# A change to a kernel

A Trainium2 kernel in raw Bass. Each change is traced through the code before it is run; then its result is given, and at the end why.

## The inputs

From the reference program:

~~~python
D_MODEL = 2048
BATCH = 1
SEQ = 256
DEPTH = 1
DN_HEADS = 8
DN_DK = 128
DN_DV = 128
CONV_W = 4
RET_HEADS = 8
RET_DK = 64
RET_DV = 128
CHUNK = 64
ROPE_BASE = 10000.0
N_KEYS = 128
N_EXPERTS = N_KEYS * N_KEYS
PK_HEADS = 8
PK_DQ = 256
PK_TOPK = 16
TOK_BLOCK = 128
PLE_DIM = 256
EPS = 1e-6
DN_QK = DN_HEADS * DN_DK
DN_V = DN_HEADS * DN_DV
CONV_CH = 2 * DN_QK + DN_V
RET_QK = RET_HEADS * RET_DK
RET_V = RET_HEADS * RET_DV
D_MIX = DN_V + RET_V
SPLIT_SIZES = (CONV_CH, DN_V, DN_HEADS, DN_HEADS, RET_QK, RET_QK, RET_V, RET_V)
IN_COLS = CONV_CH + DN_V + 2 * DN_HEADS + 2 * RET_QK + 2 * RET_V
kernel_name = "hybrid_deltanet_retention_peer_block"
_drawn_inputs = setup_inputs
def setup_inputs(seed: int = 0) -> dict:
    key = jax.random.key(seed)
    ks = jax.random.split(key, 24)
    f32 = jnp.float32
    def nrm(k, shape, scale):
        return jax.random.normal(k, shape, f32) * scale
    def gain(k, shape):
        return 1.0 + 0.02 * jax.random.normal(k, shape, f32)
    L = DEPTH
    x = nrm(ks[0], (BATCH, SEQ, D_MODEL), 1.0)
    p = nrm(ks[1], (L, BATCH, SEQ, PLE_DIM), 1.0)
    positions = (jax.random.randint(ks[2], (BATCH, 1), 0, 1024, dtype=jnp.int32)
                 + jnp.arange(SEQ, dtype=jnp.int32)[None, :])
    norm_mix = gain(ks[3], (L, D_MODEL))
    w_in = nrm(ks[4], (L, D_MODEL, IN_COLS), D_MODEL ** -0.5)
    conv_w = nrm(ks[5], (L, CONV_CH, CONV_W), CONV_W ** -0.5)
    a_log = jnp.log(jax.random.uniform(ks[6], (L, DN_HEADS), f32, 1.0, 16.0))
    dt = jnp.exp(jax.random.uniform(ks[7], (L, DN_HEADS), f32, math.log(1e-3), math.log(1e-1)))
    dt_bias = dt + jnp.log(-jnp.expm1(-dt))
    dn_norm = gain(ks[8], (L, DN_DV))
    ret_gn_w = gain(ks[9], (L, RET_V))
    ret_gn_b = nrm(ks[10], (L, RET_V), 0.02)
    w_out = nrm(ks[11], (L, D_MIX, D_MODEL), D_MIX ** -0.5)
    norm_ffn = gain(ks[12], (L, D_MODEL))
    w_pq = nrm(ks[13], (L, D_MODEL, PK_HEADS * PK_DQ), D_MODEL ** -0.5)
    sub_keys = nrm(ks[14], (L, PK_HEADS, 2, N_KEYS, PK_DQ // 2), (PK_DQ // 2) ** -0.5)
    expert_u = nrm(ks[15], (L, N_EXPERTS, D_MODEL), D_MODEL ** -0.5)
    expert_v = nrm(ks[16], (L, N_EXPERTS, D_MODEL), PK_HEADS ** -0.5)
    norm_ple = gain(ks[17], (L, D_MODEL))
    w_ple_gate = nrm(ks[18], (L, D_MODEL, D_MODEL), D_MODEL ** -0.5)
    w_ple_proj = nrm(ks[19], (L, PLE_DIM, D_MODEL), PLE_DIM ** -0.5)
    norm_final = gain(ks[20], (D_MODEL,))
    return {"x": x, "p": p, "positions": positions, "norm_mix": norm_mix, "w_in": w_in,
            "conv_w": conv_w, "a_log": a_log, "dt_bias": dt_bias, "dn_norm": dn_norm,
            "ret_gn_w": ret_gn_w, "ret_gn_b": ret_gn_b, "w_out": w_out, "norm_ffn": norm_ffn,
            "w_pq": w_pq, "sub_keys": sub_keys, "expert_u": expert_u, "expert_v": expert_v,
            "norm_ple": norm_ple, "w_ple_gate": w_ple_gate, "w_ple_proj": w_ple_proj,
            "norm_final": norm_final}
def setup_inputs(seed=0):
    import zlib
    import numpy as np
    out = dict(_drawn_inputs(seed))
    spreads = {}
    factors = {'dn_norm': 11.183,
     'ret_gn_w': 11.174,
     'ret_gn_b': 11.436,
     'norm_ffn': 7.489,
     'norm_ple': 64.0,
     'norm_final': 8.27}
    for name, (base, spread) in spreads.items():
        noise = np.random.default_rng([zlib.crc32(name.encode()), seed]).standard_normal(out[name].shape)
        drawn = base * np.exp(spread * noise) if base else spread * noise
        out[name] = __import__('jax').numpy.asarray(drawn.astype(out[name].dtype))
    for name, factor in factors.items():
        out[name] = (out[name] * factor).astype(out[name].dtype)
    return out
~~~

## The kernel

This version passes the check below. Parts that the changes do not touch are left out, as marked.

~~~python
from contextlib import ExitStack
import numpy as np
import concourse.bass as bass
from concourse import mybir
F32 = mybir.dt.float32
F32R = mybir.dt.float32r
BF16 = mybir.dt.bfloat16
I32 = mybir.dt.int32
U32 = mybir.dt.uint32
ALU = mybir.AluOpType
ACT = mybir.ActivationFunctionType
AX_X = mybir.AxisListType.X
ds = bass.ds
P = 128
SEQ = 256
TB = SEQ // P
D = 2048
# ... lines 18 to 21 left out
CONV_CH = 3 * DN_HEADS * DK
CONV_W = 4
N_KEYS = 128
PK_HEADS = 8
TOPK = 16
# ... lines 27 to 32 left out
WEIGH_UNITS = 2
WEIGHINGS = TB * PK_HEADS // WEIGH_UNITS
GATE_TILES = 4
WEIGH_TILES = WEIGH_UNITS * UNIT_TILES + GATE_TILES
WEIGH_ROUNDS = WEIGH_TILES // 4
LAST_WEIGH = WEIGH_TILES * (WEIGHINGS - 1) + GATE_TILES
SPREAD = 512
G_CHUNKS = 4
G_BLOCKS = N_KEYS // G_CHUNKS
# ... lines 42 to 49 left out
U_BANK = 6
TILE = 1024
RAW = 4
# ... lines 53 to 57 left out
T_ROW = 2 * IN_CHUNKS
FEW = 32
MANY = SEQ - FEW
FEW_GROUPS = P // FEW
FEW_STEPS = PK_HEADS * TOPK // FEW_GROUPS
# ... lines 63 to 68 stand in the diff
PQ_CHUNKS = PK_HEADS * 2
T_U = T_PQ + 2 * PQ_CHUNKS
CHUNKS = N_KEYS
T_V = T_U + 2 * CHUNKS
T_PLE = T_V + 2 * CHUNKS
T_GATE = T_PLE + 4
T_END = T_GATE + 8 * D // 512
TAKEN_OUT = IN_CHUNKS + ROW_GROUPS + D // 512 - 1
# ... lines 77 to 80 left out
C_TOKEN = 257
C_KEEP = 259
# ... lines 83 to 87 left out
def shape_consts():
    i = np.arange(P)
    keep = np.zeros((P, C_KEEP), np.float32)
# ... lines 91 to 110 left out
def build(nc, x, w_in_cols, w_in_rows, w_ab, w_out, w_pq, expert_u, u_table, v_table, w_gate, w_ple, p_t,
          positions, norm_ffn, keep_c, mix_c, norm_cols, conv_cols, sub_keys_t, ab_cols, dn_norm, ret_gn_w,
          ret_gn_b, norm_final, out, h_spill, gate_map, few_picks, few_scales):
    with ExitStack() as ctx:
        def sb(name, shape, dt=F32):
            return ctx.enter_context(nc.sbuf_tensor(name, shape, dt))
        def sem(name):
            return ctx.enter_context(nc.semaphore(name))
# ... lines 119 to 124 left out
        pre = sb("pre", [P, 2, MANY])
        stage = sb("stage", [P, 2, 2 * SEQ], F32R)
        few_pick = sb("few_pick", [P, 3, FEW_STEPS], U32)
        few_index, few_gate = few_pick[:, 0:2], few_pick[:, 2].bitcast(F32)
        few_act = sb("few_act", [P, FEW_STEPS])
        keep = sb("keep", [P, C_KEEP])
        ncol = sb("ncol", [P, 3, DC])
        gate_in_sb = sb("gate_in_sb", [P, 2, G_CHUNKS * SEQ])
# ... lines 133 to 137 left out
        few_stat = sb("few_stat", [P, 1])
        ps = ctx.enter_context(nc.psum_tensor("ps", [P, 8, 512], F32))
# ... lines 140 to 146 left out
        gates_out = small[:, 1536:1792].rearrange("p (u r) -> p u r", u=16)
        zeros = stage[:, 1, :].bitcast(F32)
        ids = small[:, 0:2 * P].bitcast(U32).rearrange("p (q u r) -> p q u r", q=2, u=PK_HEADS)
        stages = [stage[:, 0, 0:2 * MANY], stage[:, 1, 0:2 * MANY], act_pair[:, 0, 0:2 * MANY], act_pair[:, 1, 0:2 * MANY]]
        def region(start, *shape):
            n = int(np.prod(shape))
            v = arena[:, start:start + n]
            if len(shape) == 1:
                return v
            names = "abcd"[:len(shape)]
            return v.rearrange("p (" + " ".join(names) + ") -> p " + " ".join(names),
                               **dict(zip(names[1:], shape[1:])))
# ... lines 159 to 169 left out
        pos_i = region(24160, SEQ).bitcast(I32)
        mixc = region(24448, C_MIX)
        mixed = region(28672, TB, D)
        weights_landed = [sem(f"weights_landed{i}") for i in range(RAW)]
        hi_ready, lo_ready = sem("hi_ready"), sem("lo_ready")
        hi_used, lo_used = sem("hi_used"), sem("lo_used")
        held = {e: sem(f"held_{e}") for e in ("act", "dve", "pool")}
        x_landed, keep_landed, conv_landed, consts_landed = ([sem(f"x_landed{b}") for b in range(TB)], sem("keep_landed"),
                                                             sem("conv_landed"), sem("consts_landed"))
        ones_ready = sem("ones_ready")
        def few_slot(n, q):
# ... lines 181 to 187 stand in the diff
        def load_tile(sp, n, slot, src, first=False):
            if not first:
                sp.wait_ge(lo_ready, n - RAW + 1)
            sp.dma_start(raw[:, slot, :], src).then_inc(weights_landed[slot], 16)
        def round_tile(act, n, slot, use, turn, first=False):
            act.wait_ge(weights_landed[slot], 16 * turn + 16)
            if not first:
                act.wait_ge(hi_used, n - SPLIT + 1)
                act.wait_ge(lo_ready, n - SPLIT + 1)
            act.activation(hi[:, use, :], raw[:, slot, :], ACT.Copy).then_inc(hi_ready, 1)
        def rest_tile(dve, n, slot, use, first=False):
            dve.wait_ge(hi_ready, n + 1)
            if not first:
                dve.wait_ge(lo_used, n - SPLIT + 1)
            dve.tensor_tensor(lo[:, use, :], raw[:, slot, :], hi[:, use, :].bitcast(F32),
                              ALU.subtract).then_inc(lo_ready, 1)
        def tile_at(base, i, per, k):
            assert base % RAW == 0 and per % RAW == 0
            return (base + k + per * i, (base + k) % RAW, (base + k) % SPLIT,
                    (base + k) // RAW + (per // RAW) * i)
        def pair_tile(pe, n, use, k, out_ap, turn=None, tokens=SEQ):
# ... lines 209 to 222 left out
            mm.then_inc(lo_used, 1)
        def both_halves(bank):
            return ps[:, bank, :].rearrange("p (h t) -> p t h", h=2)
        def row_tile(pe, n, use, k, outs, last=7, turn=None, first_d=0):
# ... lines 227 to 241 left out
            mm.then_inc(lo_used, 1)
# ... lines 243 to 259 left out
        def dve_scale(dve, n, parts, summed):
# ... lines 261 to 266 left out
            dve.tensor_scalar(stat[:, 10:12], sums, 1.0 / D, EPS, ALU.mult, ALU.add).then_inc(mean_ready, 1)
# ... lines 268 to 359 left out
        end_dec = gate_t[:, 120:128]
        o_stat = gate_t[:, 128:176].rearrange("p (s g) -> p s g", s=3)
        ret_stat = gate_t[:, 176:176 + 64].rearrange("p (s b h) -> p s b h", s=4, b=2)
        g_end = gate_t[:, 240:248]
# ... lines 364 to 370 stand in the diff
        key_top, key_index = region(28160, 2, TOPK), region(28192, 2, TOPK).bitcast(U32)
        key_index_f = region(28224, 2, TOPK)
        best, best_index = region(28256, TOPK), region(28272, TOPK).bitcast(U32)
        best_index_f, ranks_f = region(28288, TOPK), region(28320, 2, TOPK)
        best_all = region(22528, 16, TOPK)
        picks_all = region(22784, 2, 16, TOPK)
        gates3, place_f = region(23296, 16, TOPK), region(23600, WEIGH_UNITS, TOPK)
        gate_sum = region(23552, 16)
# ... lines 379 to 384 stand in the diff
        selector_few = region(16384, P)
        ids_f = region(23600 + 64, 2, PK_HEADS, TOPK)
        ple = region(12288, TB, D)
        p_rows = region(4096, 2, SEQ)
        gate_sig = region(17408, 2, TB, 512)
        final_w = region(20480, D)
        final = region(24576, TB, D)
# ... lines 392 to 397 stand in the diff
        h_back, p_landed, final_landed = sem("h_back"), sem("p_landed"), sem("final_landed")
        sigmoid_ready, out_ready, out_stored = (sem("sigmoid_ready"), [sem(f"out_ready{b}") for b in range(TB)],
                                                sem("out_stored"))
        p_hi_ready, p_lo_ready, weighted, scale_ready = (sem("p_hi_ready"), sem("p_lo_ready"), sem("weighted"),
                                                         sem("scale_ready"))
        gate_scale_ready = sem("gate_scale_ready")
        few_scaled, ids_ready, few_written, few_read = (sem("few_scaled"), sem("ids_ready"), sem("few_written"),
                                                        sem("few_read"))
        few_rows_in, x_few_ready, few_landed = sem("few_rows_in"), sem("x_few_ready"), [sem(f"few_landed{b}") for b in range(FEW_SLOTS)]
        scales_written = sem("scales_written")
        few_done, few_pre, few_gelu = sem("few_done"), sem("few_pre"), sem("few_gelu")
        v_taken, rows_done, selector_few_ready = sem("v_taken"), sem("rows_done"), sem("selector_few_ready")
        psg = ps[:].rearrange("p b (j n) -> p b j n", j=4)
        ps2 = ps[:].rearrange("p (b c) n -> p b (c n)", c=2)
# ... lines 412 to 443 left out
        def take_ple(dve, g):
            dve.wait_ge(lo_used, T_PLE + g + 1)
            dve.tensor_copy(ple[:, :, 512 * g:512 * (g + 1)],
                            ps[:, 2 - 2 * (g % 2):4 - 2 * (g % 2), :]).then_inc(taken, 1)
        def score_bank(q, tb):
            return 2 + 2 * (q % 2) + tb
# ... lines 450 to 453 left out
        def _(sp):
            for tb in range(TB):
                sp.dma_start(xh[:, tb], x[tb * P:(tb + 1) * P, :]).then_inc(x_landed[tb], 16)
            sp.dma_start(keep[:], keep_c).then_inc(keep_landed, 16)
# ... lines 458 to 461 left out
            def stream(base, source, start, stop):
                with sp.Fori(start, stop) as i:
                    for k in range(RAW):
                        n, slot, _, _ = tile_at(base, i, RAW, k)
# ... lines 466 to 469 left out
            sp.dma_start(gate_map.rearrange("(p a f) o -> p a (f o)", p=P, f=SPREAD),
                         zeros.unsqueeze(1).broadcast_to([P, CHUNKS * MANY // SPREAD, SPREAD])).then_inc(map_cleared, 16)
# ... lines 472 to 475 left out
            def load_map(j, buf):
                sp.dma_start(gate_in_sb[:, buf, 0:G_CHUNKS * MANY], map_blocks[ds(j, 1)].rearrange("a p f -> (a p) f")
                             ).then_inc(map_landed[buf], 16)
            v_tiles = v_table.rearrange("(p c) (h f) -> h c p f", c=CHUNKS, h=2)
            def value_block(j, half=0, moved=0):
                for k in range(RAW):
                    n, slot, _, _ = tile_at(T_V + CHUNKS * half, j, RAW, k)
                    load_tile(sp, n, slot, v_tiles[half][ds((j + moved) * RAW + k, 1)].rearrange("a p f -> (a p) f"))
            for tb in range(TB):
                sp.wait_ge(gates_placed[tb], 16 * PK_HEADS * TOPK)
            sp.wait_ge(few_written, 16 * 2)
            for buf in range(2):
                load_map(buf, buf)
            with sp.Fori(0, G_BLOCKS // 2 - 1) as m:
                for buf in range(2):
                    value_block(2 * m + buf)
                    sp.wait_ge(gated, 2 * m + buf + 1)
# ... lines 493 to 505 left out
        def _(act):
# ... lines 507 to 517 left out
            def silu_chunk(c, parity):
                hold(act, "act", convolved, c + 1)
                act.activation(qkv[:, ds(c, 1), :], conv_y[:, parity:parity + 1, :], ACT.Silu).then_inc(silu_done, 1)
# ... lines 521 to 536 left out
            act.dma_start(mixed[:, 0, 0:1024], ret_gn_w.partition_broadcast(P)).then_inc(consts_landed, 16)
            act.dma_start(mixed[:, 1, 0:1024], ret_gn_b.partition_broadcast(P)).then_inc(consts_landed, 16)
            act.dma_start(pos_i, positions.partition_broadcast(P)).then_inc(consts_landed, 16)
# ... lines 540 to 543 left out
            act.activation(ab_part(0), ab_w[:, 0:8], ACT.Copy).then_inc(ab_hi_ready, 1)
# ... lines 545 to 547 left out
            act.activation(ab_part(0), ab_w[:, 8:16], ACT.Copy).then_inc(ab_hi_ready, 1)
# ... lines 549 to 567 left out
            with act.Fori(0, 8) as p:
                for k in range(4):
# ... lines 570 to 573 left out
                    if k == 2:
                        act.wait_ge(qk_summed, p + 1)
                        act.activation(roots, ps[:, 5, :], ACT.Sqrt, bias=eps_c).then_inc(qk_root, 1)
# ... lines 577 to 590 left out
            def k_to_rows(b):
                for g in range(2):
                    act.wait_ge(kv_turned, 4 * b + 2 * g + 1)
                    act.activation(k_row[:, 2 * b + g], psg[:, 2 * g], ACT.Copy).then_inc(k_rows, 1)
            k_to_rows(0)
            for tb in range(TB):
                act.wait_ge(ret_out, tb + 1)
                act.activation(mixed[:, tb, 1024:2048], ps2[:, 2 + tb], ACT.Copy).then_inc(ret_copied, 1)
# ... lines 599 to 603 left out
            def copy_inner(level):
                for g in range(4):
                    act.wait_ge(inner_done, 4 * level + g - 3)
                    act.activation(inner[:, g], psg[:, g], ACT.Copy).then_inc(inner_copied, 1)
# ... lines 608 to 619 left out
            for g in range(2):
                act.wait_ge(state_done, g + 1)
                act.activation(state[:, g], psg[:, 4 + g], ACT.Copy).then_inc(state_copied, 1)
# ... lines 623 to 645 left out
            def square_group(g, before):
                act.wait_ge(taken, before + g + 1)
# ... lines 648 to 653 left out
            for tb in range(TB):
# ... lines 655 to 659 left out
                act.activation(stat[:, 12 + tb:13 + tb], stat[:, 4 * tb + 3:4 * tb + 4], ACT.Sqrt,
                               bias=stat[:, 10 + tb:11 + tb], scale=1.0 / D).then_inc(query_root, 1)
            act.dma_start(h_spill.rearrange("(b p) d -> p b d", p=P), xh).then_inc(h_spilled, 16)
            act_turn(act, 2, 1)
            act.wait_ge(few_scaled, TB)
            act.dma_start(few_scales, stat[FEW_FROM:P, 15:16]).then_inc(scales_written, 16)
            for k in range(2, 4):
                round_tile(act, *tile_at(T_PQ, 0, 4, k))
# ... lines 668 to 674 stand in the diff
                    round_tile(act, *tile_at(T_PQ, i, 4, k))
                    if k == 1 and i >= 3 and i % 2 == 1:
                        copy_scores(i // 2 - 1)
            act.wait_ge(h_spilled, 16)
            act.sem_inc(expert_bank, 2)
# ... lines 680 to 728 stand in the diff
                    hold(act, "act", lo_used, T_V + v - 3)
                act.activation(stages[c][:, 0:MANY].unsqueeze(1), experts[:, ds(4 * r + c, 1), :],
                               ACT.Copy).then_inc(stage_hi_ready, 1)
            def value_round(half, i, here, following, first=False):
# ... lines 733 to 738 stand in the diff
                        stage_chunk(v + AHEAD, here, c + AHEAD)
                    elif following is not None:
                        if half == 0 and c == 4 - AHEAD and i is not G_BLOCKS - 1:
                            hold(act, "act", gated, i + 2)
                        stage_chunk(v + AHEAD, following, c + AHEAD - 4)
            act.wait_ge(gated, 1)
# ... lines 745 to 758 stand in the diff
            with act.Fori(8, CHUNKS // 8) as i:
                value_round(1, i, i, i + 1)
            act.wait_ge(stage_lo_ready, CHUNKS + CHUNKS // 2)
            act.dma_start(xh, h_spill.rearrange("(b p) d -> p b d", p=P)).then_inc(h_back, 16)
            act.dma_start(p_rows, p_t).then_inc(p_landed, 16)
            with act.Fori(CHUNKS // 8, G_BLOCKS - 1) as i:
                value_round(1, i, i, i + 1)
            act.wait_ge(p_landed, 16)
            act.activation(act_hi[:, 8:10, :], p_rows, ACT.Copy).then_inc(p_hi_ready, 1)
            value_round(1, G_BLOCKS - 1, G_BLOCKS - 1, None)
            warm_root(act)
            act.wait_ge(stage_lo_ready, 2 * CHUNKS)
            act.dma_start(final_w, norm_final.partition_broadcast(P)).then_inc(final_landed, 16)
# ... lines 772 to 787 left out
            def sigmoid_group(g, parity):
                act.wait_ge(lo_used, T_GATE + 8 * g + 8)
# ... lines 790 to 795 left out
            act.wait_ge(lo_used, T_END)
# ... lines 797 to 807 left out
            act.activation(final[:, 0, 0:1536], final[:, 0, 0:1536], ACT.Copy, scale=stat[:, 14:15]).then_inc(out_ready[0], 1)
        @block.vector
        def _(dve):
# ... lines 811 to 826 left out
            def convolve(c, parity):
# ... lines 828 to 830 left out
                dve.wait_ge(lo_used, 2 * c + 2)
                dve.tensor_reduce(src, both_halves(parity), AX_X, ALU.add).then_inc(taken, 1)
# ... lines 833 to 839 left out
            def take_rqk(c, parity):
                dve.wait_ge(lo_used, 2 * c + 2)
# ... lines 842 to 863 left out
            def take_rows(g, parity):
                dve.wait_ge(lo_used, T_ROW + 8 * g + 8)
                dve.tensor_scalar(rows[:, ds(g, 1)].rearrange("p a b c -> p (a b) c"),
                                  ps[:, 2 - 2 * parity:4 - 2 * parity, :], 1.0, None, ALU.mult).then_inc(taken, 1)
# ... lines 868 to 877 left out
            def gates_first():
                dve.tensor_copy(selector, ident[0:8, 0:8].unsqueeze(2).broadcast_to([8, 8, P])).then_inc(selector_ready, 1)
                dve.tensor_copy(tmp8[0:64, :], ps[0:64, 4, 0:SEQ]).then_inc(ab_copied, 1)
# ... lines 881 to 925 left out
            dve.tensor_copy(gcol, ps[:, 3, 0:80].rearrange("p (b c) -> p b c", b=2)).then_inc(decay_cols_ready, 1)
# ... lines 927 to 1106 left out
            def take_out(g, parity):
                dve.wait_ge(lo_used, T_OUT + 8 * g + 8)
                dve.tensor_tensor(xh[:, :, ds(512 * g, 512)], ps[:, 2 - 2 * parity:4 - 2 * parity, :],
                                  xn[:, :, ds(512 * g, 512)], ALU.add).then_inc(taken, 1)
            dve.wait_ge(x_again, 16)
            group_round(T_OUT, 0, take_out, first=True, skip=2)
            def sum_rest():
# ... lines 1114 to 1116 left out
                dve.tensor_scalar(stat[:, 10:12], stat[:, 8:10], 1.0 / D, EPS, ALU.mult, ALU.add).then_inc(rest_summed, 1)
            group_round(T_OUT, 1, take_out, between={13: sum_rest})
            rest_tile(dve, *tile_at(T_PQ, 0, 4, 0)[:3])
            dve.wait_ge(lo_used, T_PQ)
            for tb in range(TB):
                dve.tensor_tensor(xh[:, tb, 1536:D], ps[:, tb, :], xn[:, tb, 1536:D], ALU.add).then_inc(last_added, 1)
            for tb in range(TB):
# ... lines 1124 to 1126 left out
                for q in range(4):
                    c = slice(512 * q, 512 * q + 512)
# ... lines 1129 to 1131 left out
            rest_tile(dve, *tile_at(T_PQ, 0, 4, 1)[:3])
            def take_query(c, parity):
                dve.wait_ge(lo_used, T_PQ + 2 * c + 2)
                dve.tensor_reduce(query_t[:, ds(c, 1), :], both_halves(parity).unsqueeze(1), AX_X, ALU.add).then_inc(taken, 1)
            chunk_round(T_PQ, 0, lambda i, c: c and take_query(0, 0), skip=2)
# ... lines 1137 to 1145 stand in the diff
                rest_tile(dve, *tile_at(T_U + before, u, UNIT_TILES, k)[:3])
                if k % 2 == 1:
                    take_pre(before // 2 + UNIT_TILES // 2 * u + (k - 3) // 2, (k - 3) // 2 % 2)
            def choose(unit, tile):
# ... lines 1150 to 1200 left out
                    for k in range(2):
                        dve.tensor_reduce(picks_all[:, k, ds(unit, 1), :], picked[:, k], AX_X, ALU.add)
                    dve.drain()
                    tile(11)
            def plain(start, stop):
                with dve.Fori(start // 2, stop // 2) as i:
                    for k in range(4):
                        rest_tile(dve, *tile_at(T_U, i, 4, k)[:3])
                        if k % 2 == 1:
                            take_pre(2 * i + (k - 3) // 2, (k - 3) // 2 % 2)
            def weigh(w):
                units = slice(WEIGH_UNITS * w, WEIGH_UNITS * (w + 1))
# ... lines 1213 to 1221 stand in the diff
                dve.tensor_copy(place[:, units], place_f)
                if w == 0:
                    for k in range(1, 4):
                        rest_tile(dve, *tile_at(T_U, 0, 4, k)[:3])
                    take_pre(0, 0)
                else:
                    plain(first, first + GATE_TILES // 2)
                dve.wait_ge(gates_exp, w + 1)
                dve.tensor_reduce(gate_sum[:, 0:WEIGH_UNITS], gates3[:, units], AX_X, ALU.add)
                dve.drain()
                dve.reciprocal(gate_sum[:, 0:WEIGH_UNITS], gate_sum[:, 0:WEIGH_UNITS])
                dve.drain()
                dve.tensor_tensor(gates_out[:, units], gates3[:, units],
                                  gate_sum[:, 0:WEIGH_UNITS].unsqueeze(2).broadcast_to([P, WEIGH_UNITS, TOPK]), ALU.mult)
                dve.drain().then_inc(gates_ready, 1)
            def query_tile(u, k):
                n = PQ_CHUNKS + UNIT_TILES * 2 // 3 * u + 2 * (k // 3) + k % 3
                if k % 3 < 2:
                    rest_tile(dve, *tile_at(T_PQ, 0, 4, n)[:3])
                    if n % 2 == 1:
                        take_query(n // 2 - 1, (n // 2 - 1) % 2)
            dve.wait_ge(scores_ready, TB)
            for u in range(WEIGH_UNITS):
                choose(u, lambda k: query_tile(u, k))
            rest_tile(dve, *tile_at(T_U, 0, 4, 0)[:3])
# ... lines 1247 to 1278 stand in the diff
                rows_in = few_slots[slot]
                dve.wait_ge(few_landed[slot], 16 * landed)
                if n < FEW_STEPS:
                    e = dve.tensor_tensor_reduce(rows_in, rows_in, x_few[:, c], 1.0, 0.0, ALU.mult, ALU.add,
                                                 few_part[:, 2 * r + q:2 * r + q + 1])
                elif r == 0:
                    e = dve.tensor_scalar(few_sum[:, c], rows_in, few_act[:, 0:1], None, ALU.mult)
                else:
# ... lines 1287 to 1292 stand in the diff
                                  ALU.add).then_inc(few_pre, 1)
            def few_weigh():
# ... lines 1295 to 1310 stand in the diff
                FEW_AT[FEW_V_FROM + k * (FEW_V_TO - FEW_V_FROM) // len(halves_v)] = lambda n=n, q=q: few_half(n, q)
            def stage_rest(v):
                p, c = v % CHUNKS // 4, v % 4
                r = p if v < CHUNKS else p + next(moved for start, stop, moved in SECOND_ORDER if start <= p < stop)
                dve.wait_ge(stage_hi_ready, v + 1)
                dve.tensor_tensor(stages[c][:, MANY:2 * MANY].unsqueeze(1), experts[:, ds(4 * r + c, 1), :],
                                  stages[c][:, 0:MANY].unsqueeze(1).bitcast(F32), ALU.subtract).then_inc(stage_lo_ready, 1)
            def value_tile(half, i, c):
                v = CHUNKS * half + 4 * i + c
                rest_tile(dve, T_V + v, c % RAW, c % SPLIT)
                if v + AHEAD < 2 * CHUNKS:
                    stage_rest(v + AHEAD)
            def take_half(half):
                dve.wait_ge(lo_used, T_V + CHUNKS * (half + 1))
# ... lines 1325 to 1330 left out
            for j in range(G_BLOCKS):
                for c in range(4):
                    if c == 1 and j + 1 < G_BLOCKS:
                        if j == G_BLOCKS - 2:
                            dve.wait_ge(expert_bank, CHUNKS + 2)
# ... lines 1336 to 1405 left out
        def _(pool):
# ... lines 1407 to 1433 left out
            pool.memset(zeros, 0.0).then_inc(zeros_ready, 1)
            pool.wait_ge(taken, IN_CHUNKS)
            pool.wait_ge(trig_ready, 2)
            for x in range(2):
# ... lines 1438 to 1469 stand in the diff
                c = slice(512 * g, 512 * (g + 1))
                pool.tensor_tensor(final[:, :, c], xh[:, :, c], final_w[:, c].unsqueeze(1).broadcast_to([P, TB, 512]),
                                   ALU.mult).then_inc(weighted, 1)
        @block.tensor
        def _(pe):
            for tb in range(TB):
                pe.wait_ge(x_landed[tb], 16)
                pe.wait_ge(diag_ready, tb + 1)
                for b in range(8):
                    for k in range(tb, 4, 2):
                        d = 2 * b + k // 2
                        mm = pe.matmul(ps[:, b, k * P:(k + 1) * P], xh[:, tb, d * P:(d + 1) * P], diag[:, tb],
# ... lines 1482 to 1484 left out
            def pair_chunk(base, i, c, turn=None, bank=0, between=None, tokens=SEQ):
                for k in range(2):
                    n, _, use, _ = tile_at(base, i, 4, 2 * c + k)
# ... lines 1488 to 1509 left out
            def row_groups(base, count, taken_before, turn=None, between=None, bank=0):
                def row_round(i, turn):
                    for g in range(2):
                        pe.wait_ge(taken, taken_before - 1 + 2 * i + g)
                        for k in range(8):
                            n, _, use, _ = tile_at(base, i, 16, 8 * g + k)
# ... lines 1516 to 1522 left out
            def sum_squares(i, k):
                if not (isinstance(i, int) and i == 0) and k % 4 == 1:
                    p = 4 * i - 4 + k // 4
                    pe.wait_ge(qk_squared, p + 1)
                    pe.matmul(ps[:, 5, :], ones_m, squares, start=True, stop=True).then_inc(qk_summed, 1)
# ... lines 1528 to 1684 left out
            def expert_round(i):
                for c in range(2):
                    if not (isinstance(i, int) and i == 0):
                        pe.wait_ge(pre_ready, 2 * i + c - 1)
                    pair_chunk(T_U, i, c, bank=U_BANK, tokens=MANY,
                               between=(lambda: score_keys(3)) if isinstance(i, int) and c == 0 else None)
# ... lines 1691 to 1693 left out
            def value_round(half, i, first=False):
                for c in range(4):
                    v, use = CHUNKS * half + 4 * i + c, c % SPLIT
                    pe.wait_ge(hi_ready, T_V + v + 1)
                    pe.wait_ge(stage_lo_ready, v + 1)
                    for b in range(8):
                        if first and c == 0 and half == 1:
                            pe.wait_ge(v_taken, b + 1)
                        if first and c == 0 and half == 0 and b >= U_BANK:
                            pe.wait_ge(pre_ready, CHUNKS - 1 + b - U_BANK)
                        mm = pe.matmul(ps[:, b, 0:2 * MANY], hi[:, use, b * P:(b + 1) * P], stages[c],
                                       start=(first and c == 0), stop=False, skip_group_check=True)
                    mm.then_inc(hi_used, 1)
                    pe.wait_ge(lo_ready, T_V + v + 1)
                    for b in range(8):
                        mm = pe.matmul(ps[:, b, 0:MANY], lo[:, use, b * P:(b + 1) * P], stages[c][:, 0:MANY],
                                       start=False, stop=False, skip_group_check=True)
                    mm.then_inc(lo_used, 1)
            def expert_rows(half):
                if half == 1:
                    pe.wait_ge(v_taken, 16)
                for tb in range(TB):
                    if tb == 1:
                        pe.wait_ge(selector_few_ready, 1)
                        pe.wait_ge(few_done, 4 * FEW_STEPS)
# ... lines 1719 to 1732 left out
            def ple_tile(g):
                n, _, use, _ = tile_at(T_PLE, 0, 4, g)
# ... lines 1735 to 1753 left out
def kernel(**inputs):
# ... lines 1755 to 1768 left out
    at = _np.cumsum([0, CONV_CH, 1024, 8, 8, 512, 512, 1024, 1024])
# ... lines 1770 to 1807 left out
    args.append(nc.dram_tensor("h_spill", (SEQ, D), F32, kind="Internal").ap())
    args.append(nc.dram_tensor("gate_map", (P * CHUNKS * MANY, 1), F32, kind="Internal").ap())
    args.append(nc.dram_tensor("few_picks", (FEW, 3, PK_HEADS, TOPK), U32, kind="Internal").ap())
    args.append(nc.dram_tensor("few_scales", (FEW, 1), F32, kind="Internal").ap())
# ... lines 1812 to 1814 left out
~~~

## The check

Each version is built for the chip and then run in the instruction-level simulator with its race detector on. The run must end, and the outputs must be finite and agree with the reference within bounds. A version can fail by a data race, a semaphore race, a deadlock, NaN or inf, wrong values, a read of memory that it has not written, or a refusal by the build. The simulator fills memory that was never written with NaN and refuses most reads of bytes that still belong to an earlier tile.

## Change 1, to the kernel above

~~~diff
--- before.py
+++ after.py
@@ -63,6 +63,11 @@
 FEW_FROM = P - FEW
 AHEAD = 2
 FEW_SLOTS = 4
+FEW_KNOWN = PK_HEADS // WEIGH_UNITS - 1
+FEW_KNOWN_ROUND = 25
+DOTS_FROM = LAST_WEIGH // 2 + 2
+EARLY_DOTS = 26
+TWO_SLOTS = 18
 AB_ROUND = IN_CHUNKS // 2 - 2
 T_OUT = T_ROW + 8 * ROW_GROUPS
 T_PQ = T_OUT + 8 * D // 512
@@ -181,7 +186,12 @@
             if n < FEW_STEPS:
                 return q, n + 1
             m = 2 * (n - FEW_STEPS) + q
-            return m % FEW_SLOTS, m // FEW_SLOTS + 1 + (FEW_STEPS if m % FEW_SLOTS < 2 else 0)
+            if m < TWO_SLOTS:
+                return q, n + 1
+            k = m - TWO_SLOTS
+            return k % FEW_SLOTS, k // FEW_SLOTS + 1 + (FEW_STEPS + TWO_SLOTS // 2 if k % FEW_SLOTS < 2 else 0)
+        def block_of(unit):
+            return TB - 1 - unit // PK_HEADS
         def hold(eng, name, s, value):
             eng.wait_ge(s, value)
             eng.sem_inc(held[name], 1)
@@ -364,7 +374,7 @@
         query_t = region(12288, PQ_CHUNKS, SEQ)
         keys_t = region(26624 - 2048, PQ_CHUNKS, P)
         scores = region(28672, 16, 2, P)
-        scores_quad = region(28672, 4, 2, TB, 2 * P)
+        scores_block = region(28672, TB, PK_HEADS, 2 * P)
         key_in, key_work = region(26624, 2, P), region(26880, 2, P)
         cand, cand_work = region(27136, TOPK, TOPK), region(27392, TOPK * TOPK)
         picked = region(27648, 2, TOPK, TOPK)
@@ -379,6 +389,7 @@
         experts = region(0, CHUNKS, MANY)
         few_part = keep[:, C_IOTA:C_IOTA + 2 * FEW_STEPS]
         x_few, few_rows = region(CHUNKS * MANY, D), region(CHUNKS * SEQ - D, D)
+        few_weight = region(20480, D)
         few_sum = x_few
         few_slots = [few_rows[:, 0:TILE], few_rows[:, TILE:D], region(4608, TILE), region(4608 + TILE, TILE)]
         v_cols = [small[:, 0:8 * MANY].rearrange("p (b t) -> p b t", b=8), region(CHUNKS * MANY - 2048, 8, MANY)]
@@ -392,6 +403,7 @@
         keys_landed, scores_done, scores_ready = sem("keys_landed"), sem("scores_done"), sem("scores_ready")
         expert_bank, gates_in, gates_exp, gates_ready = (sem("expert_bank"), sem("gates_in"), sem("gates_exp"),
                                                          sem("gates_ready"))
+        pre_copied = sem("pre_copied")
         pre_ready, zeros_ready, map_cleared, gates_placed = sem("pre_ready"), sem("zeros_ready"), sem("map_cleared"), [sem(f"gates_placed{b}") for b in range(TB)]
         map_landed, gated = [sem(f"map_landed{b}") for b in range(2)], sem("gated")
         stage_hi_ready, stage_lo_ready = sem("stage_hi_ready"), sem("stage_lo_ready")
@@ -668,7 +680,7 @@
             def copy_scores(q):
                 for tb in range(TB):
                     act.wait_ge(scores_done, TB * q + tb + 1)
-                    act.activation(scores_quad[:, q, :, tb], ps[:, score_bank(q, tb), :].rearrange("p (j n) -> p j n", j=2),
+                    act.activation(scores_block[:, TB - 1 - tb, 2 * q:2 * q + 2], ps[:, score_bank(q, tb), :].rearrange("p (j n) -> p j n", j=2),
                                    ACT.Copy).then_inc(scores_ready, 1)
             for i in range(1, PQ_CHUNKS // 2):
                 for k in range(4):
@@ -680,49 +692,58 @@
             def gelu_chunk(c, parity):
                 hold(act, "act", pre_ready, c + 1)
                 act.activation(experts[:, ds(c, 1), :], pre[:, parity:parity + 1, :], ACT.Gelu).then_inc(expert_bank, 1)
+            def copy_pre(c, parity):
+                act.wait_ge(expert_bank, c + 1)
+                act.wait_ge(lo_used, T_U + 2 * c + 2)
+                act.activation(pre[:, parity], ps[:, U_BANK + parity, SEQ:SEQ + MANY], ACT.Copy).then_inc(pre_copied, 1)
             def expert_round(i, first=False):
                 for c in range(2):
                     for k in range(2):
                         round_tile(act, *tile_at(T_U, i, 4, 2 * c + k))
+                    if not (first and c == 0):
+                        copy_pre(2 * i + c - 1, 1 - c)
                     if not first:
                         gelu_chunk(2 * i + c - 2, c)
                     elif c == 0:
                         copy_scores(3)
             expert_round(0, first=True)
+            def few_to_memory():
+                act.wait_ge(ids_ready, 1)
+                act.wait_ge(gates_ready, FEW_KNOWN + 1)
+                act.dma_start(few_picks[:, 0:2], ids[FEW_FROM:P]).then_inc(few_written, 16)
+                act.dma_start(few_picks[:, 2].bitcast(F32), gates_out[FEW_FROM:P, 0:PK_HEADS]).then_inc(few_written, 16)
+                act.wait_ge(scales_written, 16)
+            def few_rows_of(g):
+                at = slice(g * FEW, (g + 1) * FEW)
+                act.dma_start(x_few[at], h_spill[MANY:SEQ, :]).then_inc(few_rows_in, 16)
+                act.dma_start(few_stat[at], few_scales).then_inc(few_read, 16)
+            def few_picks_of(g):
+                at = slice(g * FEW, (g + 1) * FEW)
+                picks = slice(g * FEW_STEPS, (g + 1) * FEW_STEPS)
+                act.dma_start(few_pick[at], few_picks.rearrange("s q h r -> s q (h r)")[:, :, picks]).then_inc(few_read, 16)
             for w in range(WEIGHINGS):
                 units = slice(WEIGH_UNITS * w, WEIGH_UNITS * (w + 1))
                 act.wait_ge(gates_in, w + 1)
                 act.activation(gates3[:, units], gates3[:, units], ACT.Exp).then_inc(gates_exp, 1)
+                if w == FEW_KNOWN + 1:
+                    few_to_memory()
+                if w == FEW_KNOWN + 3:
+                    act.wait_ge(x_few_ready, 2)
                 if w > 0:
                     expert_round(WEIGH_ROUNDS * w)
-                if w < WEIGHINGS - 1:
+                if w in (FEW_KNOWN + 1, FEW_KNOWN + 2):
+                    if w == FEW_KNOWN + 2:
+                        act.wait_ge(few_written, 16 * 2)
+                    for r in range(1, WEIGH_ROUNDS):
+                        expert_round(WEIGH_ROUNDS * w + r)
+                        if r <= FEW_GROUPS:
+                            (few_rows_of if w == FEW_KNOWN + 1 else few_picks_of)(r - 1)
+                        elif w == FEW_KNOWN + 1 and r == FEW_GROUPS + 1:
+                            act.dma_start(few_weight, norm_ffn.partition_broadcast(P)).then_inc(few_rows_in, 16)
+                elif w < WEIGHINGS - 1:
                     with act.Fori(WEIGH_ROUNDS * w + 1, WEIGH_ROUNDS * (w + 1)) as i:
                         expert_round(i)
-            FEW_ROUND = LAST_WEIGH // 4 + 2
-            with act.Fori(LAST_WEIGH // 4, FEW_ROUND) as i:
-                expert_round(i)
-            act.wait_ge(ids_ready, 1)
-            act.dma_start(few_picks[:, 0:2], ids[FEW_FROM:P]).then_inc(few_written, 16)
-            act.dma_start(few_picks[:, 2].bitcast(F32),
-                          gates_out.rearrange("p (h b) r -> p h b r", b=TB)[FEW_FROM:P, :, TB - 1, :]
-                          ).then_inc(few_written, 16)
-            act.wait_ge(scales_written, 16)
-            for g in range(FEW_GROUPS):
-                at = slice(g * FEW, (g + 1) * FEW)
-                expert_round(FEW_ROUND + g)
-                act.dma_start(x_few[at], h_spill[MANY:SEQ, :]).then_inc(few_rows_in, 16)
-                act.dma_start(few_stat[at], few_scales).then_inc(few_read, 16)
-            expert_round(FEW_ROUND + 4)
-            act.dma_start(few_rows, norm_ffn.partition_broadcast(P)).then_inc(few_rows_in, 16)
-            expert_round(FEW_ROUND + 5)
-            act.wait_ge(few_written, 16 * 2)
-            for g in range(FEW_GROUPS):
-                at = slice(g * FEW, (g + 1) * FEW)
-                picks = slice(g * FEW_STEPS, (g + 1) * FEW_STEPS)
-                act.dma_start(few_pick[at], few_picks.rearrange("s q h r -> s q (h r)")[:, :, picks]).then_inc(few_read, 16)
-                if g % 2 == 1:
-                    expert_round(FEW_ROUND + 6 + g // 2)
-            with act.Fori(FEW_ROUND + 8, CHUNKS // 2) as i:
+            with act.Fori(LAST_WEIGH // 4, CHUNKS // 2) as i:
                 expert_round(i)
             def stage_chunk(v, r, c, first=False):
                 if not first:
@@ -733,6 +754,8 @@
                 for c in range(4):
                     v = CHUNKS * half + 4 * i + c
                     round_tile(act, T_V + v, c % RAW, c % SPLIT, T_V // RAW + CHUNKS // RAW * half + i)
+                    if first and c == 0:
+                        copy_pre(CHUNKS - 1, 1)
                     if first and c < 2:
                         gelu_chunk(CHUNKS - 2 + c, c)
                     if c < 4 - AHEAD:
@@ -745,14 +768,16 @@
             for c in range(AHEAD):
                 stage_chunk(c, 0, c, first=True)
             value_round(0, 0, 0, 1, first=True)
-            with act.Fori(1, G_BLOCKS - 1) as i:
+            with act.Fori(1, FEW_KNOWN_ROUND) as i:
+                value_round(0, i, i, i + 1)
+            act.wait_ge(few_pre, 1)
+            act.activation(few_act[:], few_act[:], ACT.Gelu).then_inc(few_gelu, 1)
+            with act.Fori(FEW_KNOWN_ROUND, G_BLOCKS - 1) as i:
                 value_round(0, i, i, i + 1)
             value_round(0, G_BLOCKS - 1, G_BLOCKS - 1, SECOND_ORDER[0][2])
             with act.Fori(0, 3) as i:
                 value_round(1, i, i + 4, i + 5)
             value_round(1, 3, 7, 0)
-            act.wait_ge(few_pre, 1)
-            act.activation(few_act[:], few_act[:], ACT.Gelu).then_inc(few_gelu, 1)
             with act.Fori(4, 7) as i:
                 value_round(1, i, i - 4, i - 3)
             value_round(1, 7, 3, 8)
@@ -1137,9 +1162,8 @@
             with dve.Fori(1, PQ_CHUNKS // 4) as i:
                 chunk_round(T_PQ, i, lambda i, c: take_query(2 * i + c - 1, 1 - c))
             def take_pre(c, parity):
-                dve.wait_ge(lo_used, T_U + 2 * c + 2)
-                dve.wait_ge(expert_bank, c + 1)
-                dve.tensor_reduce(pre[:, parity, :], both_halves(U_BANK + parity)[:, 0:MANY, :], AX_X,
+                dve.wait_ge(pre_copied, c + 1)
+                dve.tensor_tensor(pre[:, parity], ps[:, U_BANK + parity, 0:MANY], pre[:, parity],
                                   ALU.add).then_inc(pre_ready, 1)
             def expert_tile(w, u, k):
                 before = LAST_WEIGH - WEIGH_TILES * (WEIGHINGS - w)
@@ -1213,9 +1237,8 @@
                 first = (LAST_WEIGH - WEIGH_TILES * (WEIGHINGS - 1 - w) - GATE_TILES) // 2
                 top_first = best_all[:, units, 0:1].broadcast_to([P, WEIGH_UNITS, TOPK])
                 dve.tensor_tensor(gates3[:, units], best_all[:, units], top_first, ALU.subtract).then_inc(gates_in, 1)
-                for tb in range(TB):
-                    dve.tensor_scalar(place_f[:, tb::TB], picks_all[:, 1, units][:, tb::TB], float(MANY),
-                                      keep[:, C_TOKEN + tb:C_TOKEN + tb + 1], ALU.mult, ALU.add)
+                token = C_TOKEN + block_of(WEIGH_UNITS * w)
+                dve.tensor_scalar(place_f, picks_all[:, 1, units], float(MANY), keep[:, token:token + 1], ALU.mult, ALU.add)
                 dve.drain()
                 dve.scalar_tensor_tensor(place_f, picks_all[:, 0, units], float(N_KEYS * MANY), place_f, ALU.mult, ALU.add)
                 dve.drain()
@@ -1247,32 +1270,29 @@
             take_query(PQ_CHUNKS - 1, 1)
             weigh(0)
             dve.wait_ge(scores_ready, 8)
+            def few_ids():
+                dve.scalar_tensor_tensor(ids_f[:, 0], picks_all[:, 0, 0:PK_HEADS], float(N_KEYS), picks_all[:, 1, 0:PK_HEADS],
+                                         ALU.mult, ALU.add)
+                dve.drain()
+                for q in range(2):
+                    dve.tensor_scalar(ids_f[:, 1 - q], ids_f[:, 0], 2.0, 1.0 - q, ALU.mult, ALU.add)
+                    dve.drain()
+                dve.tensor_copy(ids, ids_f).then_inc(ids_ready, 1)
+            def few_norm():
+                dve.wait_ge(few_rows_in, 16 * (FEW_GROUPS + 1))
+                dve.wait_ge(few_read, 16 * 2 * FEW_GROUPS)
+                for q in range(2):
+                    c = slice(TILE * q, TILE * (q + 1))
+                    dve.scalar_tensor_tensor(x_few[:, c], x_few[:, c], few_stat[:], few_weight[:, c], ALU.mult,
+                                             ALU.mult).then_inc(x_few_ready, 1)
             for w in range(1, WEIGHINGS):
                 with dve.Fori(0, WEIGH_UNITS) as u:
                     choose(WEIGH_UNITS * w + u, lambda k: expert_tile(w, u, k))
                 weigh(w)
-            few_chosen = picks_all.rearrange("p k (h b) r -> p k h b r", b=TB)[:, :, :, TB - 1, :]
-            dve.scalar_tensor_tensor(ids_f[:, 0], few_chosen[:, 0], float(N_KEYS), few_chosen[:, 1], ALU.mult, ALU.add)
-            dve.drain()
-            for q in range(2):
-                dve.tensor_scalar(ids_f[:, 1 - q], ids_f[:, 0], 2.0, 1.0 - q, ALU.mult, ALU.add)
-                dve.drain()
-            dve.tensor_copy(ids, ids_f).then_inc(ids_ready, 1)
-            FEW_CHUNK = CHUNKS - 8
-            plain(LAST_WEIGH // 2, FEW_CHUNK)
-            dve.wait_ge(few_rows_in, 16 * (FEW_GROUPS + 1))
-            dve.wait_ge(few_read, 16 * 2 * FEW_GROUPS)
-            for q in range(2):
-                c = slice(TILE * q, TILE * (q + 1))
-                dve.scalar_tensor_tensor(x_few[:, c], x_few[:, c], few_stat[:], few_rows[:, c], ALU.mult,
-                                         ALU.mult).then_inc(x_few_ready, 1)
-                plain(FEW_CHUNK + 2 * q, FEW_CHUNK + 2 * q + 2)
-            plain(FEW_CHUNK + 4, CHUNKS)
-            def apply_gates(j):
-                dve.wait_ge(map_landed[j % 2], 16 * (j // 2) + 16)
-                a = experts[:, ds(G_CHUNKS * j, G_CHUNKS), :]
-                dve.tensor_tensor(a, a, gate_in_sb[:, j % 2, 0:G_CHUNKS * MANY].rearrange("p (c t) -> p c t", c=G_CHUNKS),
-                                  ALU.mult).then_inc(gated, 1)
+                if w == FEW_KNOWN:
+                    few_ids()
+                if w == FEW_KNOWN + 2:
+                    few_norm()
             def few_half(n, q):
                 r, c = n % FEW_STEPS, slice(TILE * q, TILE * (q + 1))
                 slot, landed = few_slot(n, q)
@@ -1287,6 +1307,18 @@
                     e = dve.scalar_tensor_tensor(few_sum[:, c], rows_in, few_act[:, r:r + 1], few_sum[:, c],
                                                  ALU.mult, ALU.add)
                 e.then_inc(few_done, 1)
+            halves_u = [(n, q) for n in range(FEW_STEPS) for q in range(2)]
+            for c in range(LAST_WEIGH // 2, CHUNKS):
+                for k in range(2):
+                    rest_tile(dve, *tile_at(T_U, c // 2, 4, 2 * (c % 2) + k)[:3])
+                take_pre(c - 1, (c - 1) % 2)
+                if DOTS_FROM <= c < DOTS_FROM + EARLY_DOTS:
+                    few_half(*halves_u[c - DOTS_FROM])
+            def apply_gates(j):
+                dve.wait_ge(map_landed[j % 2], 16 * (j // 2) + 16)
+                a = experts[:, ds(G_CHUNKS * j, G_CHUNKS), :]
+                dve.tensor_tensor(a, a, gate_in_sb[:, j % 2, 0:G_CHUNKS * MANY].rearrange("p (c t) -> p c t", c=G_CHUNKS),
+                                  ALU.mult).then_inc(gated, 1)
             def few_sums():
                 dve.drain()
                 dve.tensor_reduce(few_act[:], few_part.rearrange("p (r q) -> p r q", q=2), AX_X,
@@ -1295,16 +1327,16 @@
                 dve.wait_ge(few_gelu, 1)
                 dve.tensor_tensor(few_act[:], few_act[:], few_gate, ALU.mult)
                 dve.drain()
-            halves_u = [(n, q) for n in range(FEW_STEPS) for q in range(2)]
             halves_v = [(n, q) for n in range(FEW_STEPS, 2 * FEW_STEPS) for q in range(2)]
             def few_work(half, i, c):
                 at = 16 * half * 8 + 4 * i + c
                 if at in FEW_AT:
                     FEW_AT[at]()
             FEW_AT = {}
-            FEW_U_FROM, FEW_U_TO, FEW_V_FROM, FEW_V_TO = 2, 140, 147, 253
-            for k, (n, q) in enumerate(halves_u):
-                FEW_AT[FEW_U_FROM + k * (FEW_U_TO - FEW_U_FROM) // len(halves_u)] = lambda n=n, q=q: few_half(n, q)
+            FEW_U_FROM, FEW_U_TO, FEW_V_FROM, FEW_V_TO = 2, 4 * FEW_KNOWN_ROUND - 3, 4 * FEW_KNOWN_ROUND + 2, 253
+            late_u = halves_u[EARLY_DOTS:]
+            for k, (n, q) in enumerate(late_u):
+                FEW_AT[FEW_U_FROM + k * (FEW_U_TO - FEW_U_FROM) // len(late_u)] = lambda n=n, q=q: few_half(n, q)
             FEW_AT[FEW_U_TO] = few_sums
             FEW_AT[FEW_V_FROM - 1] = few_weigh
             for k, (n, q) in enumerate(halves_v):
@@ -1438,32 +1470,38 @@
                 rotate(pool, 2, x).then_inc(k_rotated, 1)
             meet(pool)
             pool.wait_ge(map_cleared, 16)
+            def fetch(n, q):
+                r, table = n % FEW_STEPS, u_table if n < FEW_STEPS else v_table
+                slot, _ = few_slot(n, q)
+                k = 2 * (n - FEW_STEPS) + q - TWO_SLOTS
+                if k >= FEW_SLOTS:
+                    pool.wait_ge(few_done, 2 * n + q - FEW_SLOTS + 1)
+                elif k >= 2:
+                    pool.wait_ge(stage_lo_ready, CHUNKS + 14)
+                elif n >= 1:
+                    pool.wait_ge(few_done, 2 * n + q - 1)
+                pool.indirect_dma_start(few_slots[slot], None, table.rearrange("e (h f) -> (e h) f", h=2),
+                                        bass.IndirectOffsetOnAxis(ap=few_index[:, q, r:r + 1], axis=0)
+                                        ).then_inc(few_landed[slot], 16)
+            fetches = [(n, q) for n in range(2 * FEW_STEPS) for q in range(2)]
             for w in range(WEIGHINGS):
                 pool.wait_ge(gates_ready, w + 1)
                 for unit in range(WEIGH_UNITS * w, WEIGH_UNITS * (w + 1)):
-                    if unit >= TB:
-                        pool.wait_ge(gates_placed[unit % TB], 16 * TOPK * (unit // TB))
+                    b, before = block_of(unit), unit % PK_HEADS
+                    if before > 0:
+                        pool.wait_ge(gates_placed[b], 16 * TOPK * before)
                     for r in range(TOPK):
-                        n = P if unit % TB == 0 else FEW_FROM
+                        n = P if b == 0 else FEW_FROM
                         pool.indirect_dma_start(
                             gate_map, bass.IndirectOffsetOnAxis(ap=place[0:n, unit, r:r + 1], axis=0),
-                            gates_out[0:n, unit, r:r + 1], None, compute_op=ALU.add).then_inc(gates_placed[unit % TB], 16)
-            pool.wait_ge(few_read, 16 * 2 * FEW_GROUPS)
-            pool.wait_ge(x_few_ready, 2)
-            for n in range(2 * FEW_STEPS):
-                r, table = n % FEW_STEPS, u_table if n < FEW_STEPS else v_table
-                for q in range(2):
-                    slot, _ = few_slot(n, q)
-                    m = 2 * (n - FEW_STEPS) + q
-                    if m >= FEW_SLOTS:
-                        pool.wait_ge(few_done, 2 * n + q - FEW_SLOTS + 1)
-                    elif m >= 2:
-                        pool.wait_ge(stage_lo_ready, CHUNKS + 14)
-                    elif n >= 1:
-                        pool.wait_ge(few_done, 2 * n + q - 1)
-                    pool.indirect_dma_start(few_slots[slot], None, table.rearrange("e (h f) -> (e h) f", h=2),
-                                            bass.IndirectOffsetOnAxis(ap=few_index[:, q, r:r + 1], axis=0)
-                                            ).then_inc(few_landed[slot], 16)
+                            gates_out[0:n, unit, r:r + 1], None, compute_op=ALU.add).then_inc(gates_placed[b], 16)
+                        if w == WEIGHINGS - 1 and r % 2 == 1:
+                            k = TOPK * (unit % WEIGH_UNITS) + r
+                            if k == 1:
+                                pool.wait_ge(few_read, 16 * 2 * FEW_GROUPS)
+                            fetch(*fetches[k // 2])
+            for n, q in fetches[TOPK * WEIGH_UNITS // 2:]:
+                fetch(n, q)
             pool.wait_ge(final_landed, 16)
             for g in range(3):
                 pool.wait_ge(taken, TAKEN_PLE + g + 1)
~~~

### Trace

1. Diff in order.
- Constants: FEW_KNOWN, FEW_KNOWN_ROUND 25, DOTS_FROM, EARLY_DOTS 26, TWO_SLOTS 18.
- `few_slot` keeps two slots for the first 18 value halves; `block_of` is new.
- `scores_quad` becomes `scores_block`.
- New view `few_weight` at arena 20480 to 22528; new semaphore `pre_copied`.
- `copy_scores` writes the new score layout.
- ACT: `copy_pre` reads PSUM banks 6 and 7 into `pre`; the few-token DMAs move into weighings 4 and 5.
- ACT value part: a last `copy_pre(CHUNKS - 1, 1)`, and the few gelu moves to round 25 of half 0.
- DVE: `take_pre` becomes an add; `weigh` uses one token column; `few_ids` and `few_norm` move into the weighing loop; 26 dots move into the expert phase.
- Pool: `fetch` is interleaved with the last placements; the `x_few_ready` wait is removed.

2. Score layout. `scores` has unit stride 2*P. `scores_block[:, TB - 1 - tb, 2 * q:2 * q + 2]` puts head h of block 1 at unit h and of block 0 at unit 8 + h, which is what `block_of` returns. Does the first `choose` read too early? Units 0 and 1 are heads 0 and 1 of block 1, both from q = 0, so `dve.wait_ge(scores_ready, TB)` covers them. The remaining units follow `dve.wait_ge(scores_ready, 8)`. Each weighing takes two units of the same block, so one token column suffices.

3. Split of the bank reduction. `copy_pre` copies `ps[:, U_BANK + parity, SEQ:SEQ + MANY]`, the second half as `both_halves` names it; DVE adds columns 0:MANY. The add has one PSUM and one SBUF input, which is legal for VectorE. Can ACT and DVE touch one bank at once? `dve.wait_ge(pre_copied, c + 1)` orders them. PE returns to a bank only after `pre_ready` 2i + c - 1, which follows both reads.

4. Counts of `expert_bank`: it starts at 2. `copy_pre(0)` needs 1 and `copy_pre(1)` needs 2, both met. `copy_pre(71)` needs 72, i.e. gelu chunk 69, issued in the previous half round. `copy_pre(127)` needs 128, i.e. gelu 125, issued in round 63. Overwriting `pre` before gelu has read it is thereby excluded.

5. Tile numbers. `tile(11)` is the last call in `choose`, and `query_tile` steps by `UNIT_TILES * 2 // 3`; these fit UNIT_TILES = 12. Then WEIGH_TILES = 28, WEIGH_ROUNDS = 7, WEIGHINGS = 8, LAST_WEIGH = 200. `DOTS_FROM` = 102 and 102 + 26 = 128 fits the chunk loop exactly. The definition of UNIT_TILES is left out, but the argument in step 8 needs only the alignment of the two engines' loops.

6. Few data to memory. FEW_KNOWN = 8 // 2 - 1 = 3. `few_ids` runs after `weigh(3)`, when units 0 to 7 are chosen, with drains between dependent operations. ACT at w = 4 waits `ids_ready` 1 and `gates_ready` 4, both given by the end of weighing 3. `x_few` at 28672 to 30720 covers scores of units 0 to 7, which are spent by then. `few_weight` at 20480 lies under experts chunks from 91 on; ACT's wait for `x_few_ready` at w = 6 precedes those gelus. These placements hold.

7. Who supplies what `few_norm` waits for? It runs on DVE after `weigh(5)`: `dve.wait_ge(few_rows_in, 16 * (FEW_GROUPS + 1))` is 80 and `dve.wait_ge(few_read, 16 * 2 * FEW_GROUPS)` is 128. At w = 4 ACT issues `few_rows_of` four times after rounds 29 to 32 and the weight after round 33: `few_rows_in` reaches 80, `few_read` only 64. The other 64 come from `few_picks_of`, issued at w = 5 after `expert_round(35 + r)` for r = 1 to 4, i.e. after rounds 36 to 39.

8. How far can ACT get while DVE sits in `few_norm`? DVE at w = 5: `before` = 200 - 28 * 3 = 116, so `choose` subtracts tiles 116 to 139. In `weigh(5)`, `first` = (200 - 56 - 4) / 2 = 70, so `plain(70, 72)` does tiles 140 to 143 (round 35) and `take_pre` 69 and 70. Nothing of round 36 has been done by DVE when it reaches `few_norm`; tiles 144 onward belong to `choose` at w = 6, after it.

ACT in `expert_round(36)`, c = 0: `copy_pre(71, 1)` needs `lo_used` T_U + 144, which PE can give; `gelu_chunk(70, 0)` needs `pre_ready` 71, also given. At c = 1, `copy_pre(72, 0)` executes `act.wait_ge(lo_used, T_U + 2 * c + 2)` with T_U + 146. Those two uses require PE to have the low parts of tiles 144 and 145, written by DVE's `rest_tile`. DVE has not issued them.

So ACT stops inside round 36, before `few_picks_of(0)`. DVE waits for `few_read` 128, which stands at 64; ACT waits for DVE's tiles; PE waits for `lo_ready`. Could another queue supply the count? In the printed lines only ACT's `few_rows_of` and `few_picks_of` increment `few_read`, eight times, exactly 128. Pool's `few_read` wait comes later and only waits. The cycle does not depend on DMA or engine timing.

9. Does a different unit size open the cycle? DVE at the end of weighing w has done 4 + WEIGH_TILES * w tiles, which is rounds through WEIGH_ROUNDS * w. ACT's round WEIGH_ROUNDS * w + 1 always needs the next tiles through `copy_pre`. The answer is the same.

10. Pool. Placement waits: `before` is unit % 8, and each block reaches 16 * 8 * 16, as the sync queue expects. Fetch at m = 18 has index 82 and waits `few_done` 81, covering index 80 in slot 0. Slots 2 and 3 (4608 to 6656, chunks 20 to 29) wait for `stage_lo_ready` 142; half 1 starts with rounds 4 to 7, so chunks 28 and 29 are v = 140 and 141, covered. The early fetches write 30720 to 32768, the scores of units 8 to 15, only after `gates_ready` 8, so `choose` is finished with them. `few_half` runs after `few_norm` on DVE, with the drains of `choose` and `weigh` at w = 6 and 7 between them, so losing Pool's `x_few_ready` wait leaves that order in place.

11. Ranking. The layouts, the split reduction and the slots close. The certain fault is the `few_read` 128 wait in `few_norm` at w = 5, whose second half ACT issues only after rounds needing DVE's later tiles. A stall there is expected, before any output is written.

Verdict before the run: it deadlocks (chance of passing: 3 in 100).

### Result

The version deadlocked.

~~~text
DeadlockException: Deadlock detected!
simulate(): machine quiescent with 24 timeline(s) still parked — deadlock:
  core 0 I-12474: parked on SemWait { wait: SyncWait { sync_type: semaphore, id: 105, ant_name: Some("lo_ready"), wait_mode: sem_ge_reg, wait_value: None, wait_reg: Some("PE_tmp_12462") }, receive_overhead_ns: 29 }
  core 0 I-13563: parked on SemWait { wait: SyncWait { sync_type: semaphore, id: 105, ant_name: Some("lo_ready"), wait_mode: sem_ge_reg, wait_value: None, wait_reg: Some("SP_tmp_256") }, receive_overhead_ns: 0 }
  core 0 I-2242: parked on SemWait { wait: SyncWait { sync_type: semaphore, id: 105, ant_name: Some("lo_ready"), wait_mode: sem_ge_imm, wait_value: Some(321), wait_reg: None }, receive_overhead_ns: 8 }
[cut]
~~~

## Trying a fix

Steps 7 and 8 found it. PE and SP park on register-held `lo_ready` counts; the third line's 321 is likely ACT's `round_tile` in round 36, slightly before `copy_pre(72, 0)`. `few_norm` must stop counting `few_picks_of`, because it reads only `few_stat`: 64.

~~~diff
--- before.py
+++ after.py
@@ -1281,5 +1281,5 @@
             def few_norm():
                 dve.wait_ge(few_rows_in, 16 * (FEW_GROUPS + 1))
-                dve.wait_ge(few_read, 16 * 2 * FEW_GROUPS)
+                dve.wait_ge(few_read, 16 * FEW_GROUPS)
                 for q in range(2):
                     c = slice(TILE * q, TILE * (q + 1))
~~~

The 64 comes from `few_rows_of`, issued in weighing 4, so DVE goes on and ACT reaches `few_picks_of`. Those later increments need DVE's tiles past `few_norm`, hence are ordered after the wait: no semaphore race. Pool's wait for 128 still guards `few_pick`, and `few_landed` carries that order to DVE. The main risk is hidden: the left-out `take_pre(CHUNKS - 1, 1)` must come after `apply_gates(0)`, and the space under `ids` must be free early. Chance of passing: 72 in 100.

The patched version passed the check.

The run confirms that `few_norm`'s count of 128 was the only deadlock the check meets; the patched version was not run on a chip. The patch cures the fault, adds no order and gives up no part of the change; no other place needed mending for the check to pass. "It reads only `few_stat`" is too narrow: `few_norm` also reads `x_few` and `few_weight`, under `few_rows_in`. The forecast's two risks guessed at left-out lines.

## Why change 1 failed

The deciding rule comes from the code: a wait whose increments follow work behind that wait never ends. Before the change the same wait stood after `plain(LAST_WEIGH // 2, FEW_CHUNK)`, which supplied the tiles that ACT needed to issue its picks. A chip would hang too; the Trainium skill's page on debugging hangs names unsatisfiable semaphore waits as a cause. Not run there.

The trace in hindsight. Steps 7 and 8 decided it, and their counts hold. Step 8 names `copy_pre(72, 0)` as the stop, while in the code `round_tile` for T_U + 146 comes first and waits for `lo_ready` at n - SPLIT + 1; with SPLIT likely 2, which rests on a left-out line, that tile already stops ACT, still inside round 36. UNIT_TILES = 12 in step 5 is inferred, as its definition is left out. The pass of the patched version settles the doubts of steps 2 to 4, 6 and 10 for the simulator only.

To carry over. When a wait moves earlier in one engine's program, list every increment its count includes and check that each is issued before the issuing engine needs work placed behind that wait. A semaphore shared by two groups of DMAs lets a wait demand the later group as well; a smaller count is safe only where the later increments are ordered after the wait or after the ones it counts.
